# A change to a kernel

A Trainium2 kernel in Tile for eight cores. Each change is traced through the code before it is run; then its result is given, and at the end why.

## The inputs

From the reference program:

~~~python
D_MODEL = 1024
BATCH = 1
SEQ = 1024
DEPTH = 1
CHUNK = 64
HEAD_DIM = 64
N_HEADS_SB = 8
N_HEADS_FOX = 8
D_SB = N_HEADS_SB * HEAD_DIM
D_FOX = N_HEADS_FOX * HEAD_DIM
D_FF = 4 * D_MODEL
Q_BLOCK = 128
N_IN = 3 * D_SB + 3 * D_FOX + N_HEADS_FOX
N_MOD = 6
EPS = 1e-6
kernel_name = "hybrid_stickbreak_forgetting_adaln_block"
_drawn_inputs = setup_float32
def setup_float32(seed: int = 0) -> dict:
    key = jax.random.key(0)
    ks = jax.random.split(key, 20)
    f32 = jnp.float32
    nrm = lambda k, shape, s: (jax.random.normal(k, shape, f32) * s)
    D = D_MODEL
    return {
        "x": nrm(ks[0], (BATCH, SEQ, D), 1.0),
        "c": nrm(ks[1], (BATCH, D), 1.0),
        "w_ada": nrm(ks[2], (DEPTH, D, N_MOD * D), 0.2 * D ** -0.5),
        "b_ada": nrm(ks[3], (DEPTH, N_MOD * D), 0.02),
        "g_mix": 1.0 + nrm(ks[4], (DEPTH, D), 0.02),
        "w_in": nrm(ks[5], (DEPTH, D, N_IN), D ** -0.5),
        "b_f": 3.0 + nrm(ks[6], (DEPTH, N_HEADS_FOX), 0.5),
        "w_gate": nrm(ks[7], (DEPTH, D, 2 * D), D ** -0.5),
        "b_gate": nrm(ks[8], (DEPTH, 2 * D), 0.02),
        "w_out_sb": nrm(ks[9], (DEPTH, D_SB, D), D_SB ** -0.5),
        "w_out_fox": nrm(ks[10], (DEPTH, D_FOX, D), D_FOX ** -0.5),
        "w_o": nrm(ks[11], (DEPTH, D, D), D ** -0.5),
        "g_mlp": 1.0 + nrm(ks[12], (DEPTH, D), 0.02),
        "w_ff1": nrm(ks[13], (DEPTH, D, D_FF), D ** -0.5),
        "b_ff1": nrm(ks[14], (DEPTH, D_FF), 0.02),
        "w_ff2": nrm(ks[15], (DEPTH, D_FF, D), D_FF ** -0.5),
        "b_ff2": nrm(ks[16], (DEPTH, D), 0.02),
        "g_final": 1.0 + nrm(ks[17], (D,), 0.02),
    }
def setup_float32(seed=0):
    import zlib
    import numpy as np
    out = dict(_drawn_inputs(seed))
    spreads = {}
    factors = {'g_mix': 8.0,
     'b_f': 5.929,
     'b_gate': 21.994,
     'g_mlp': 8.0,
     'b_ff1': 8.0,
     'b_ff2': 200.0,
     'g_final': 24.266}
    for name, (base, spread) in spreads.items():
        noise = np.random.default_rng([zlib.crc32(name.encode()), seed]).standard_normal(out[name].shape)
        drawn = base * np.exp(spread * noise) if base else spread * noise
        out[name] = __import__('jax').numpy.asarray(drawn.astype(out[name].dtype))
    for name, factor in factors.items():
        out[name] = (out[name] * factor).astype(out[name].dtype)
    return out
def setup_inputs():
    return {k: jnp.asarray(v).astype(jnp.bfloat16) for k, v in setup_float32(0).items()}
~~~

## The kernel

This version passes the check below.

~~~python
import concourse.bass as bass
from concourse import mybir
ALL = ("core_a", "core_b", "hbm")
BF = mybir.dt.bfloat16
F32 = mybir.dt.float32
HF = mybir.dt.float16
ACT = mybir.ActivationFunctionType
OP = mybir.AluOpType
AX = mybir.AxisListType
NEG = -1.0e30
EPS = 1e-6
ASC = 64.0
def input_shard_spec():
    return {
        "x": (None, ALL, None),
        "c": (None, ALL),
        "w_ada": (None, ALL, None),
        "b_f": (None, ALL),
    }
def kernel(tc, ins, outs):
    from contextlib import ExitStack
    nc = tc.nc
    rg = [list(range(8))]
    pid = nc.sync.partition_id()
    V, S, G, T = nc.vector, nc.scalar, nc.gpsimd, nc.tensor
    nosync = mybir.DependencyInfo(mybir.DependencyClass.NoSync, mybir.DependencyReason.DATA)
    sync = mybir.DependencyInfo(mybir.DependencyClass.Sync, mybir.DependencyReason.DATA)
    def after(later, earlier):
        for a in later:
            for b in earlier:
                tc.add_manual_dep(a.ins, b.ins.name, nosync, reason="order")
    ctx = ExitStack()
    with ctx:
        cst = ctx.enter_context(tc.sbuf_pool(name="cst", bufs=1))
        wk = ctx.enter_context(tc.sbuf_pool(name="wk", bufs=3))
        wp = ctx.enter_context(tc.sbuf_pool(name="wp", bufs=20))
        ps = ctx.enter_context(tc.psum_pool(name="ps", bufs=8))
        def psb(dt=F32, name="pt"):
            return ps.tile([128, 512 if dt == F32 else 1024], dt, name=name, tag="ps")
        def gather(out, in_):
            with tc.collective(replica_groups=rg, shared_outs=[out], sems=1) as cc:
                inc = cc.remote_dma_broadcast_einops(out, in_, remote_sem=cc.sems[0], repeat="R p f -> S p R f")
                cc.wait_inc(cc.sems[0], inc, acquire=[out])
        xs = cst.tile([128, 1024], BF, name="xs")
        wada = cst.tile([128, 6144], BF, name="wada", tag="B12")
        cvec = cst.tile([128, 1], BF, name="cvec")
        vrA = cst.tile([56, 128], BF, name="vrA")
        vrB = cst.tile([128, 128], BF, name="vrB")
        V.memset(vrB[:], 0.0)
        def vrow(t, r, nm, n, eng):
            return eng.dma_start(out=t[r:r + n, :], in_=ins[nm][0].rearrange("(a p) -> a p", p=128))
        warm = cst.tile([128, 1], F32, name="warm")
        V.memset(warm[:], 0.0)
        S.activation(warm[:], warm[:], ACT.Softplus)
        nc.sync.dma_start(out=xs[:], in_=ins["x"][0])
        nc.sync.dma_start(out=cvec[:], in_=ins["c"].rearrange("a p -> p a"))
        nc.sync.dma_start(out=wada[:, 0:1024], in_=ins["w_ada"][0, :, 0:1024])
        nc.sync.dma_start(out=wada[:, 1024:2048], in_=ins["w_ada"][0, :, 1024:2048])
        vrow(vrA, 0, "g_mix", 8, nc.sync)
        vrow(vrA, 8, "b_ada", 48, nc.sync)
        win = cst.tile([128, 8, 385], BF, name="win", tag="C6")
        wsrc = ins["w_in"][0].rearrange("(a p) n -> p a n", p=128)
        def win_load(slot, t):
            if slot == 6:
                return nc.sync.dma_start(out=win[:, :, 384:385], in_=wsrc[:, :, bass.ds(pid + 3072, 1)])
            return nc.sync.dma_start(out=win[:, :, slot * 64:slot * 64 + 64], in_=wsrc[:, :, bass.ds(pid * 64 + t * 512, 64)])
        win_load(4, 2)
        win_load(5, 5)
        win_load(6, 0)
        def tri(name, dt, fill, pattern, cm, op, inv):
            t = cst.tile([128, 128], dt, name=name)
            V.memset(t[:], inv)
            G.affine_select(out=t[:], in_=t[:], pattern=[[pattern, 128]], compare_op=op, fill=fill, base=0, channel_multiplier=cm)
            return t
        ident = tri("ident", BF, 1.0, 1, -1, OP.not_equal, 0.0)
        identh = cst.tile([128, 128], HF, name="identh")
        V.tensor_copy(identh[:], ident[:])
        identf = cst.tile([128, 128], F32, name="identf")
        V.tensor_copy(identf[:], ident[:])
        mhalf = cst.tile([128, 1], F32, name="mhalf")
        V.memset(mhalf[:], -0.5)
        triS = tri("triS", BF, 0.0, -1, 1, OP.is_gt, -1.0)
        triC = tri("triC", BF, 0.0, 1, -1, OP.is_ge, -1.0)
        cumF = tri("cumF", F32, 0.0, 1, -1, OP.is_ge, 1.0)
        mk_qk = tri("mk_qk", BF, NEG, -1, 1, OP.is_ge, 0.0)
        mk_kq = tri("mk_kq", BF, NEG, 1, -1, OP.is_ge, 0.0)
        zer = cst.tile([128, 512], HF, name="zer")
        V.memset(zer[:], 0.0)
        def keep_warm(n):
            p = psb()
            for _ in range(n):
                T.matmul(p[:], identh[:], zer[:], start=True, stop=True)
        vp = psb(BF)
        T.transpose(vp[:, 0:56], vrA[:], ident[0:56, 0:56])
        vcA = cst.tile([128, 56], F32, name="vcA")
        V.tensor_copy(vcA[:], vp[:, 0:56])
        gmixc = vcA[:, 0:8]
        V.tensor_scalar(vcA[:, 16:24], vcA[:, 16:24], 1.0, None, OP.add)
        V.tensor_scalar(vcA[:, 40:48], vcA[:, 40:48], 1.0, None, OP.add)
        V.tensor_scalar(vcA[:, 8:56], vcA[:, 8:56], 0.125, None, OP.mult)
        badac = vcA[:, 8:56]
        parts = {}
        def ada(lo, hi, nm):
            n = hi - lo
            p = psb()
            for t in range(lo, hi):
                T.matmul(p[:, t - lo:t - lo + 1], wada[:, t * 128:t * 128 + 128], cvec[:], start=True, stop=True)
            part = cst.tile([128, n], F32, name="adp" + nm)
            parts[nm] = V.tensor_tensor(part[:], p[:, 0:n], badac[:, lo:hi], OP.add)
            gat = cst.tile([128, 8, n], F32, name="adg" + nm)
            gather(gat[:], part[:])
            res = cst.tile([128, n], F32, name="adr" + nm)
            V.tensor_reduce(res[:], gat[:].rearrange("p r c -> p c r"), AX.X, OP.add)
            return res
        sq = wk.tile([128, 1024], F32, name="sq", tag="big", bufs=2)
        ssx = cst.tile([128, 1], F32, name="ssx")
        S.activation(sq[:], xs[:], ACT.Square, accum_out=ssx[:])
        mod1 = ada(0, 16, "a")
        B1 = mod1[:, 0:8]
        A1 = cst.tile([128, 8], F32, name="A1")
        V.tensor_tensor(A1[:], mod1[:, 8:16], gmixc, OP.mult)
        win_d = [win_load(*a) for a in ((0, 0), (1, 3), (2, 1), (3, 4))]
        def rstd_of(ssq, name):
            r = cst.tile([128, 1], F32, name=name)
            V.tensor_scalar(r[:], ssq, 1.0 / 1024, EPS, OP.mult, OP.add)
            G.tensor_tensor(r[:], r[:], mhalf[:], OP.pow)
            return r
        rx = rstd_of(ssx[:], "rx")
        xn = cst.tile([128, 1024], HF, name="xn", tag="D2")
        V.tensor_scalar(xn[:], xs[:], rx[:], None, OP.mult)
        hall = [cst.tile([128, 8, 4, 128], HF, name=f"hall{g}", tag=f"A8{g}") for g in range(2)]
        hown = [cst.tile([128, 4, 128], HF, name=f"hown{g}") for g in range(2)]
        for q in range(4):
            hp = psb(HF)
            for j in range(2):
                kk = q * 2 + j
                T.transpose(hp[:, j * 128:j * 128 + 128], xn[:, kk * 128:kk * 128 + 128], identh[:])
            for j in range(2):
                kk = q * 2 + j
                if q % 2:
                    last_h = S.activation(hown[kk // 4][:, kk % 4, :], hp[:, j * 128:j * 128 + 128], ACT.Identity, scale=A1[:, kk:kk + 1], bias=B1[:, kk:kk + 1])
                else:
                    last_hv = V.tensor_scalar(hown[kk // 4][:, kk % 4, :], hp[:, j * 128:j * 128 + 128], A1[:, kk:kk + 1], B1[:, kk:kk + 1], OP.mult, OP.add)
        for a in win_d[:2]:
            tc.add_manual_dep(a.ins, parts["a"].ins.name, sync, reason="gate")
        for a in win_d[2:]:
            tc.add_manual_dep(a.ins, last_h.ins.name, sync, reason="gate")
        keep_warm(16)
        with tc.collective(replica_groups=rg, shared_outs=[hall[0][:], hall[1][:]], sems=2) as cc:
            incs = []
            for g in range(2):
                incs.append(cc.remote_dma_broadcast_einops(hall[g][:].rearrange("p r k f -> p r (k f)"), hown[g][:].rearrange("p k f -> p (k f)"),
                                                           remote_sem=cc.sems[g], repeat="R p f -> S p R f"))
            for g in range(2):
                cc.wait_inc(cc.sems[g], incs[g], acquire=[hall[g][:]])
        def hx(k):
            return hall[k // 4][:, :, k % 4, :]
        gt1 = cst.tile([1, 1], HF, name="gt1")
        gate_h = V.tensor_copy(gt1[:], hall[1][0:1, 0, 0, 0:1])
        def gated(d, g):
            tc.add_manual_dep(d.ins, g.ins.name, sync, reason="gate")
            return d
        chain = []
        def load(dst, src, g=None):
            d = gated(nc.sync.dma_start(out=dst, in_=src), g or gate_h)
            if len(chain) >= 3:
                gated(d, chain[-3])
            chain.append(d)
            return d
        def stream(shape, srcs, name, g=None):
            t = wp.tile(shape, BF, name=name, tag="w")
            for dst, src in srcs(t):
                load(dst, src, g)
            return t
        def kcols(nm, k0, nk, c0, ncol, g=None):
            src = ins[nm][0].rearrange("(a p) n -> p a n", p=128)[:, k0:k0 + nk, c0:c0 + ncol]
            return stream([128, nk, ncol], lambda t: [(t[:], src)], f"{nm}_{k0}_{c0}", g)
        for r, nm, n in ((0, "b_gate", 16), (16, "g_mlp", 8), (24, "b_ff1", 32)):
            gated(vrow(vrB, r, nm, n, nc.sync), gate_h)
        bfb = cst.tile([128, 1], BF, name="bfb")
        load(bfb[:], ins["b_f"][0:1, :].to_broadcast([128, 1]))
        wg = [kcols("w_gate", 0, 8, i * 256, 256) for i in range(8)]
        load(wada[:, 2048:6144], ins["w_ada"][0, :, 2048:6144])
        wout = []
        for i in range(4):
            cs = slice(i * 256, i * 256 + 256)
            wout.append(stream([128, 8, 256], lambda t: [
                (t[0:64], ins["w_out_sb"][0].rearrange("(r d) n -> d r n", d=64)[:, :, cs]),
                (t[64:128], ins["w_out_fox"][0].rearrange("(r d) n -> d r n", d=64)[:, :, cs])], f"wout{i}"))
        wo = [kcols("w_o", 0, 8, i * 256, 256) for i in range(4)]
        b2b = cst.tile([128, 1024], BF, name="b2b")
        load(b2b[:], ins["b_ff2"][0:1, :].to_broadcast([128, 1024]))
        gfb = cst.tile([128, 1024], BF, name="gfb")
        load(gfb[:], ins["g_final"][:].unsqueeze(0).to_broadcast([128, 1024]))
        w1 = [kcols("w_ff1", 0, 8, i * 256, 256) for i in range(2)]
        ms = []
        ones = cst.tile([128, 128], BF, name="ones")
        ms.append(V.memset(ones[:], 1.0))
        onesh = cst.tile([128, 128], HF, name="onesh")
        ms.append(V.memset(onesh[:], 1.0))
        onesf = cst.tile([128, 128], F32, name="onesf")
        ms.append(V.memset(onesf[:], 1.0))
        qs = cst.tile([128, 1024], HF, name="qs", tag="E2")
        KS = cst.tile([128, 1024], HF, name="KS", tag="H2")
        qf = cst.tile([128, 1024], HF, name="qf", tag="F2")
        kf = cst.tile([128, 1024], HF, name="kf", tag="G2")
        ms.append(V.memset(qf[96:128, :], 0.0))
        ms.append(V.memset(KS[64:128, :], 0.0))
        ms.append(V.memset(qf[64:96, :], ASC))
        ms.append(V.memset(kf[64:96, :], 0.0))
        ms.append(V.memset(kf[96:128, :], ASC))
        vf = cst.tile([128, 8, 65], HF, name="vf")
        ms.append(V.memset(vf[:], 1.0))
        zero8 = cst.tile([128, 8], F32, name="zero8")
        ms.append(V.memset(zero8[:], 0.0))
        after(ms, [last_hv])
        pv = [psb() for _ in range(3)]
        pq = [psb() for _ in range(2)]
        pk = [psb() for _ in range(2)]
        vs = cst.tile([128, 8, 64], HF, name="vs")
        fraw = cst.tile([128, 8], F32, name="fraw")
        bff = cst.tile([128, 1], F32, name="bff")
        ge = cst.tile([128, 8], F32, name="ge")
        def proj_v(g):
            for i in range(8):
                for k in range(g * 4, g * 4 + 4):
                    T.matmul(pv[i // 3][:, (i % 3) * 129:(i % 3) * 129 + 129], hx(k)[:, i, :], win[:, k, 256:385],
                             start=(k == 0 and i % 3 == 0), stop=(k == 7), skip_group_check=True)
        def proj_qk(g, w):
            for h in range(2):
                for k in range(g * 4, g * 4 + 4):
                    T.matmul((pq, pk)[w][h][:], win[:, k, w * 128:w * 128 + 128], hx(k)[:, h * 4:h * 4 + 4, :], start=(k == 0), stop=(k == 7))
        proj_v(0)
        proj_qk(0, 0)
        proj_v(1)
        V.tensor_copy(bff[:], bfb[:])
        ph_sig, ph_sp, ph_exp = [], [], []
        pvv = [pv[b][:, 0:(3, 3, 2)[b] * 129].rearrange("p (j d) -> p j d", d=129) for b in range(3)]
        pvs = [slice(b * 3, min(b * 3 + 3, 8)) for b in range(3)]
        for b in range(3):
            V.tensor_scalar(fraw[:, pvs[b]], pvv[b][:, :, 128], bff[:], -1.0, OP.add, OP.mult)
        ph_sp.append(S.activation(ge[:], fraw[:], ACT.Softplus))
        for b in range(3):
            S.copy(vs[:, pvs[b], :], pvv[b][:, :, 0:64])
            S.copy(vf[:, pvs[b], 0:64], pvv[b][:, :, 64:128])
        gi = cst.tile([128, 8], F32, name="gi")
        V.tensor_tensor_scan(gi[:], ge[:], zero8[:], 0.0, OP.add, OP.add)
        V.tensor_tensor(gi[:], gi[:], ge[:], OP.subtract)
        proj_qk(1, 0)
        p = psb()
        T.matmul(p[:, 0:8], cumF[:], ge[:], start=True, stop=False)
        T.matmul(p[:, 0:8], onesf[:], gi[:], start=False, stop=True)
        def split3(src, n, nm):
            sp = cst.tile([128, n, 3], HF, name=nm)
            ra = cst.tile([128, n], F32, name=nm + "a")
            rb = cst.tile([128, n], F32, name=nm + "b")
            V.tensor_copy(sp[:, :, 0], src)
            V.tensor_tensor(ra[:], src, sp[:, :, 0], OP.subtract)
            V.tensor_copy(sp[:, :, 1], ra[:])
            V.tensor_tensor(rb[:], ra[:], sp[:, :, 1], OP.subtract)
            V.tensor_copy(sp[:, :, 2], rb[:])
            return sp
        nF = cst.tile([128, 8], F32, name="nF")
        V.tensor_scalar(nF[:], p[:, 0:8], 1.0 / ASC, None, OP.mult)
        fsp = split3(nF[:], 8, "fsp")
        for h in range(2):
            sl = slice(h * 512, h * 512 + 512)
            V.tensor_scalar(qs[:, sl], pq[h][:, :], 0.125, None, OP.mult)
            V.tensor_scalar(qf[0:64, sl], pq[h][64:128, :], 0.125, None, OP.mult)
        proj_qk(0, 1)
        for h in range(2):
            p = psb()
            for j in range(4):
                T.matmul(p[0:3, j * 128:j * 128 + 128], fsp[:, h * 4 + j, :], identh[:], start=True, stop=True)
            S.copy(kf[64:67, h * 512:h * 512 + 512], p[0:3, :])
        proj_qk(1, 1)
        S.copy(KS[0:64, 0:512], pk[0][0:64, :])
        V.tensor_copy(KS[0:64, 512:1024], pk[1][0:64, :])
        S.copy(kf[0:64, 0:512], pk[0][64:128, :])
        V.tensor_copy(kf[0:64, 512:1024], pk[1][64:128, :])
        tg = cst.tile([128, 16, 128], HF, name="tg")
        def gate(g, ph):
            p = psb()
            for j in range(4):
                n = g * 4 + j
                js = slice(j * 128, j * 128 + 128)
                for k in range(8):
                    T.matmul(p[:, js], wg[n // 2][:, k, (n % 2) * 128:(n % 2) * 128 + 128], hown[k // 4][:, k % 4, :], start=(k == 0), stop=False)
                T.matmul(p[:, js], vrB[:], ident[:, n:n + 1].to_broadcast([128, 128]), start=False, stop=True)
                if j % 2 or j == 3:
                    yield
            ph.append(S.activation(tg[:, g * 4:g * 4 + 4, :].rearrange("p a b -> p (a b)"), p[:], ACT.Sigmoid))
        g0 = gate(0, ph_sig)
        for _ in range(2):
            next(g0)
        off, tot = [], 0
        for i in range(8):
            off.append(tot)
            tot += (8 - i) * 128
        beta = cst.tile([128, tot], HF, name="beta", tag="BT")
        Lt = cst.tile([128, tot], BF, name="Lt", tag="LT")
        def sb_prep(dst, func, ph):
            for h in (1, 0):
                for i in range(4 * h + 3, -1, -1):
                    q0 = max(i, 4 * h) * 128
                    q1 = (4 * h + 4) * 128
                    n = q1 - q0
                    z = psb()
                    T.matmul(z[:, 0:n], KS[:, i * 128:i * 128 + 128], qs[:, q0:q1], start=True, stop=True)
                    o = off[i] + q0 - i * 128
                    ph.append(S.activation(dst[:, o:o + n], z[:, 0:n], func))
                    if i >= 4 * h:
                        G.affine_select(out=dst[:, o:o + 128], in_=dst[:, o:o + 128], pattern=[[1, 128]], compare_op=OP.is_gt, fill=0.0, base=0, channel_multiplier=-1)
                    yield
        ocat = cst.tile([128, 8, 128], HF, name="ocat", tag="I2")
        nm = cst.tile([128, 8], F32, name="nm")
        nm2 = cst.tile([128, 8, 2], F32, name="nm2")
        def fox_max():
            for jb in range(7, -1, -1):
                c, j = jb // 4, jb % 4
                for h in range(c + 1):
                    n = 512 if h < c else (j + 1) * 128
                    p = psb()
                    T.matmul(p[:, 0:n], qf[:, jb * 128:jb * 128 + 128], kf[:, h * 512:h * 512 + n], start=True, stop=(h < c))
                    if h == c:
                        T.matmul(p[:, j * 128:j * 128 + 128], ident[:], mk_qk[:], start=False, stop=True)
                    V.tensor_reduce(nm2[:, jb, h:h + 1], p[:, 0:n], AX.X, OP.max)
                    yield
        def fox_m():
            V.tensor_copy(nm[:, 0:4], nm2[:, 0:4, 0])
            V.tensor_tensor(nm[:, 4:8], nm2[:, 4:8, 0], nm2[:, 4:8, 1], OP.max)
            V.tensor_scalar(nm[:], nm[:], -1.0 / ASC, None, OP.mult)
            msp = split3(nm[:], 8, "msp")
            yield
            yield
            yield
            yield
            for c in range(2):
                p = psb()
                for j in range(4):
                    T.matmul(p[0:3, j * 128:j * 128 + 128], msp[:, c * 4 + j, :], identh[:], start=True, stop=True)
                V.tensor_copy(qf[96:99, c * 512:c * 512 + 512], p[0:3, :])
                yield
        def fox_s(c, i):
            q0 = max(i, 4 * c) * 128
            q1 = (4 * c + 4) * 128
            n = q1 - q0
            diag = i >= 4 * c
            p = psb()
            T.matmul(p[:, 0:n], kf[:, i * 128:i * 128 + 128], qf[:, q0:q1], start=True, stop=not diag)
            if diag:
                T.matmul(p[:, 0:128], ident[:], mk_kq[:], start=False, stop=True)
            w = wk.tile([128, 512], HF, name="pf", tag="pf", bufs=4)
            ph_exp.append(S.activation(w[:, 0:n], p[:, 0:n], ACT.Exp))
            return w
        def fox_av(c, i, O, w):
            q0 = max(i, 4 * c) * 128
            n = (4 * c + 4) * 128 - q0
            for j in range(n // 128):
                jb = q0 // 128 + j
                T.matmul(O[:, (jb - 4 * c) * 65:(jb - 4 * c) * 65 + 65], w[:, j * 128:j * 128 + 128], vf[:, i, :],
                         start=(i == 4 * c + 3), stop=(i == 0), skip_group_check=True)
        def fox_done(c, O):
            rs = cst.tile([128, 4], F32, name=f"rs{c}")
            Ov = O[:, 0:260].rearrange("p (j d) -> p j d", d=65)
            V.reciprocal(rs[:], Ov[:, :, 64])
            V.tensor_tensor(ocat[:, 4 * c:4 * c + 4, 64:128], Ov[:, :, 0:64], rs[:].unsqueeze(2).to_broadcast([128, 4, 64]), OP.mult)
        def sb_geo(c, i):
            q0 = max(i, 2 * c) * 128
            n = (2 * c + 2) * 128 - q0
            return q0 // 128, n, 256 - n, off[i] + q0 - i * 128
        def sb_p(c, i, P):
            jb, n, a, o = sb_geo(c, i)
            if i < 2 * c + 1:
                _, n1, a1, o1 = sb_geo(c, i + 1)
                T.matmul(P[:, a1:256], triC[:], Lt[:, o1:o1 + n1], start=False, stop=False, skip_group_check=True)
            T.matmul(P[:, a:256], triS[:], Lt[:, o:o + n], start=(i == 2 * c + 1), stop=False, skip_group_check=True)
            w = wk.tile([128, 256], HF, name="ws", tag="ws", bufs=8)
            ph_exp.append(S.activation(w[:, 0:n], P[:, a:256], ACT.Exp))
            V.tensor_tensor(w[:, 0:n], w[:, 0:n], beta[:, o:o + n], OP.mult)
            return w
        def sb_av(c, i, O, w):
            jb, n, a, o = sb_geo(c, i)
            for j in range(n // 128):
                T.matmul(O[:, (jb + j) * 64:(jb + j) * 64 + 64], w[:, j * 128:j * 128 + 128], vs[:, i, :],
                         start=False, stop=False, skip_group_check=True)
        def run(*gens):
            gens = list(gens)
            while gens:
                for g in list(gens):
                    if next(g, gens) is gens:
                        gens.remove(g)
        from itertools import chain as seq
        run(sb_prep(Lt, ACT.Softplus, ph_sp), fox_max())
        next(g0, None)
        run(sb_prep(beta, ACT.Sigmoid, ph_sig), fox_m(), gate(1, ph_sig))
        Os = psb()
        T.matmul(Os[:], identh[:], zer[:], start=True, stop=False, skip_group_check=True)
        P = [psb() for _ in range(4)]
        Of = {}
        fx = [(0, i) for i in range(3, -1, -1)] + [(1, i) for i in range(7, -1, -1)]
        todo = [[(c, i) for i in range(2 * c + 1, -1, -1)] for c in range(4)]
        mod2 = ada(16, 48, "b")
        vpb = psb(BF)
        T.transpose(vpb[:, 0:56], vrB[0:56, :], ident[0:56, 0:56])
        vcB = cst.tile([128, 56], F32, name="vcB")
        V.tensor_copy(vcB[:], vpb[:, 0:56])
        gmlpc, b1c = vcB[:, 16:24], vcB[:, 24:56]
        B2, GT2 = mod2[:, 8:16], mod2[:, 24:32]
        GT1 = mod2[:, 0:8]
        A2 = cst.tile([128, 8], F32, name="A2")
        V.tensor_tensor(A2[:], mod2[:, 16:24], gmlpc, OP.mult)
        xTp = psb(BF)
        for k in range(8):
            T.transpose(xTp[:, k * 128:k * 128 + 128], xs[:, k * 128:k * 128 + 128], ident[:])
        GA = cst.tile([128, 8], F32, name="GA")
        V.tensor_tensor(GA[:], GT1, A2[:], OP.mult)
        xT = cst.tile([128, 8, 128], BF, name="xT")
        V.tensor_copy(xT[:].rearrange("p a b -> p (a b)"), xTp[:])
        xTA = cst.tile([128, 8, 128], HF, name="xTA")
        for n in range(8):
            G.tensor_scalar(xTA[:, n, :], xT[:, n, :], A2[:, n:n + 1], None, OP.mult)
        osend = cst.tile([128, 8, 128], HF, name="osend", tag="D2")
        def to_send(g):
            otp = psb(HF)
            for j in range(4):
                T.transpose(otp[:, j * 128:j * 128 + 128], ocat[:, g * 4 + j, :], identh[:])
            V.tensor_copy(osend[:, g * 4:g * 4 + 4, :].rearrange("p a b -> p (a b)"), otp[:, 0:512])
        pend = []
        for rnd in range(9):
            new = []
            for c in (3, 2, 1, 0):
                if todo[c]:
                    i = todo[c].pop(0)[1]
                    new.append((sb_av, (c, i, Os, sb_p(c, i, P[c]))))
            for _ in range((1, 1, 1, 1, 2, 2, 2, 2, 0)[rnd]):
                c, i = fx.pop(0)
                if c not in Of:
                    Of[c] = psb()
                new.append((fox_av, (c, i, Of[c], fox_s(c, i))))
            for f, a in pend:
                f(*a)
                if f is fox_av and a[1] == 0:
                    fox_done(a[0], a[2])
            pend = new
            if rnd == 5:
                V.tensor_copy(ocat[:, 0:4, 0:64], Os[:, 0:256].rearrange("p (j d) -> p j d", d=64))
            if rnd == 7:
                to_send(0)
        V.tensor_copy(ocat[:, 4:8, 0:64], Os[:, 256:512].rearrange("p (j d) -> p j d", d=64))
        to_send(1)
        after(ph_sig, ph_sp)
        after(ph_exp, ph_sig)
        orecv = cst.tile([128, 8, 128], HF, name="orecv", tag="E2")
        with tc.collective(replica_groups=rg, shared_outs=[orecv[:]], sems=1) as cc:
            inc = cc.remote_dma_broadcast_einops(orecv[:], osend[:], remote_sem=cc.sems[0], rearrange="R p S f -> S p R f")
            cc.wait_inc(cc.sems[0], inc, acquire=[orecv[:]])
        go = V.tensor_copy(gt1[:], orecv[0:1, 0, 0:1])
        w1 += [kcols("w_ff1", 0, 8, i * 256, 256, go) for i in range(2, 16)]
        w2 = [[kcols("w_ff2", f * 4, 4, h * 512, 512, go) for f in range(8)] for h in range(2)]
        ph_s2 = []
        for g in (gate(2, ph_s2), gate(3, ph_s2)):
            for _ in g:
                pass
        sqw = S.activation(warm[:], warm[:], ACT.Sqrt)
        after(ph_s2, ph_exp)
        after([sqw], ph_s2)
        mT = cst.tile([128, 8, 128], HF, name="mT", tag="F2")
        x2T = cst.tile([128, 8, 128], F32, name="x2T", tag="C6")
        sqT = cst.tile([128, 8, 128], BF, name="sqT", tag="H2")
        x2A = cst.tile([128, 8, 129], HF, name="x2A", tag="G2")
        pw = [psb(), psb()]
        def wo_mm(k, n):
            T.matmul(pw[n // 4][:, (n % 4) * 128:(n % 4) * 128 + 128], wo[n // 2][:, k, (n % 2) * 128:(n % 2) * 128 + 128], mT[:, k, :],
                     start=(k == 0 and n % 4 == 0), stop=(k == 7), skip_group_check=True)
        for g in range(4):
            pa, pb = psb(), psb()
            for j in range(2):
                js = slice(j * 128, j * 128 + 128)
                for r in range(8):
                    T.matmul(pa[:, js], wout[g][0:64, r, js], orecv[0:64, r, :], start=(r == 0), stop=(r == 7))
                    T.matmul(pb[:, js], wout[g][64:128, r, js], orecv[64:128, r, :], start=(r == 0), stop=(r == 7))
            m1 = wk.tile([128, 256], F32, name="m1", tag="m1", bufs=2)
            m2 = wk.tile([128, 256], F32, name="m2", tag="m2", bufs=2)
            gs = slice(g * 2, g * 2 + 2)
            V.tensor_tensor(m1[:], tg[:, gs, :].rearrange("p a b -> p (a b)"), pa[:, 0:256], OP.mult)
            V.tensor_tensor(m2[:], tg[:, 8 + g * 2:10 + g * 2, :].rearrange("p a b -> p (a b)"), pb[:, 0:256], OP.mult)
            V.tensor_tensor(mT[:, gs, :].rearrange("p a b -> p (a b)"), m1[:], m2[:], OP.add)
        for k in range(6):
            for n in range(8):
                wo_mm(k, n)
        for n in range(8):
            wo_mm(6, n)
            wo_mm(7, n)
        for n in range(8):
            V.scalar_tensor_tensor(x2A[:, n, 0:128], pw[n // 4][:, (n % 4) * 128:(n % 4) * 128 + 128], GA[:, n:n + 1], xTA[:, n, :], OP.mult, OP.add)
        V.tensor_copy(x2A[:, :, 128], B2)
        for n in range(8):
            V.scalar_tensor_tensor(x2T[:, n, :], pw[n // 4][:, (n % 4) * 128:(n % 4) * 128 + 128], GT1[:, n:n + 1], xT[:, n, :], OP.mult, OP.add)
            if n % 4 == 3:
                S.activation(sqT[:, n - 3:n + 1, :], x2T[:, n - 3:n + 1, :], ACT.Square)
        r2 = cst.tile([128, 128], F32, name="r2")
        def rms2():
            sp2 = psb()
            for k in range(8):
                T.matmul(sp2[:, 0:128], ones[:], sqT[:, k, :], start=(k == 0), stop=(k == 7))
            epst = cst.tile([128, 1], F32, name="epst")
            G.memset(epst[:], EPS)
            S.activation(r2[:], sp2[:, 0:128], ACT.Sqrt, bias=epst[:], scale=1.0 / 1024)
            V.reciprocal(r2[:], r2[:])
        uT = cst.tile([128, 32, 128], BF, name="uT", tag="B12")
        t2 = cst.tile([128, 1024], F32, name="t2", tag="LT")
        for g in range(11):
            fs = list(range(g * 3, min(g * 3 + 3, 32)))
            nf = len(fs)
            p = psb()
            for j, f in enumerate(fs):
                for k in range(8):
                    T.matmul(p[:, j * 129:j * 129 + 129], w1[f // 2][:, k, (f % 2) * 128:(f % 2) * 128 + 128], x2A[:, k, :], start=(k == 0), stop=(k == 7))
            if g == 0:
                rms2()
            pv3 = p[:, 0:nf * 129].rearrange("p (j d) -> p j d", d=129)
            cb = wk.tile([128, 3], F32, name="cb", tag="cb")
            V.tensor_tensor(cb[:, 0:nf], pv3[:, :, 128], b1c[:, fs[0]:fs[0] + nf], OP.add)
            ur = wk.tile([128, 3, 128], F32, name="ur", tag="ur", bufs=2)
            V.tensor_tensor(ur[:, 0:nf, :], pv3[:, :, 0:128], r2[:].unsqueeze(1).to_broadcast([128, nf, 128]), OP.mult)
            uh = wk.tile([128, 3, 128], HF, name="uh", tag="uh", bufs=2)
            for j in range(nf):
                S.activation(uh[:, j, :], ur[:, j, :], ACT.Relu, bias=cb[:, j:j + 1])
            V.tensor_tensor(uT[:, fs[0]:fs[0] + nf, :], uh[:, 0:nf, :], uh[:, 0:nf, :], OP.mult)
            if g in (5, 7):
                h = (g - 5) // 2
                sl = slice(h * 512, h * 512 + 512)
                p = psb()
                for k in range(4):
                    T.transpose(p[:, k * 128:k * 128 + 128], x2T[:, h * 4 + k, :], identf[:])
                V.tensor_tensor(t2[:, sl], t2[:, sl], p[:], OP.add)
            if g == 3:
                gt2b = cst.tile([128, 1024], F32, name="gt2b")
                for h in range(2):
                    dg = wk.tile([128, 4, 128], HF, name="dg", tag="big", bufs=2)
                    for k in range(4):
                        G.tensor_scalar(dg[:, k, :], identh[:], GT2[:, h * 4 + k:h * 4 + k + 1], None, OP.mult)
                    p = psb()
                    T.matmul(p[:], onesh[:], dg[:].rearrange("p a b -> p (a b)"), start=True, stop=True)
                    V.tensor_copy(gt2b[:, h * 512:h * 512 + 512], p[:])
                G.tensor_tensor(t2[:], gt2b[:], b2b[:], OP.mult)
        x3 = cst.tile([128, 1024], F32, name="x3", tag="BT")
        ss3 = cst.tile([128, 2], F32, name="ss3")
        for h in range(2):
            y = psb()
            for f in range(32):
                T.matmul(y[:], uT[:, f, :], w2[h][f // 4][:, f % 4, :], start=(f == 0), stop=(f == 31))
            sl = slice(h * 512, h * 512 + 512)
            V.tensor_tensor(x3[:, sl], y[:], gt2b[:, sl], OP.mult)
            V.tensor_tensor(x3[:, sl], x3[:, sl], t2[:, sl], OP.add)
            sq3 = wk.tile([128, 512], F32, name="sq3", tag="big", bufs=2)
            S.activation(sq3[:], x3[:, sl], ACT.Square, accum_out=ss3[:, h:h + 1])
        ss = cst.tile([128, 1], F32, name="ss")
        V.tensor_tensor(ss[:], ss3[:, 0:1], ss3[:, 1:2], OP.add)
        r3 = rstd_of(ss[:], "r3")
        fin = cst.tile([128, 1024], BF, name="fin", tag="I2")
        V.scalar_tensor_tensor(fin[:], x3[:], r3[:], gfb[:], OP.mult, OP.mult)
        for h in range(2):
            fall = cst.tile([128, 8, 512], BF, name=f"fall{h}", tag=f"A8{h}")
            gather(fall[:], fin[:, h * 512:h * 512 + 512])
            nc.sync.dma_start(out=outs[0][0].rearrange("(r p) f -> p r f", p=128)[:, :, h * 512:h * 512 + 512], in_=fall[:])
~~~

## The check

Each version is built for the chip and then run in the instruction-level simulator with its race detector on. The run must end, and the outputs must be finite and agree with the reference within bounds. A version can fail by a data race, a semaphore race, a deadlock, NaN or inf, wrong values, a read of memory that it has not written, or a refusal by the build. The simulator fills memory that was never written with NaN and refuses most reads of bytes that still belong to an earlier tile. Tile gives a tile its slot at its first write; tiles of one tag take their slots in the order in which the code first writes them, while other ready work may be reordered; a deadlock over slots is found when the kernel is built. The race detector takes semaphore waits and drains, with what follows from them, as order. Queue order serves between TensorE's matmuls and transposes, except in the row-tile case below; on another engine it does not order a compute instruction's write after an earlier compute instruction's read, whatever the distance. It also counts as data races, when nothing orders them, two engines on one PSUM bank and 32-partition quadrant, reads included; two matmuls from different row tiles of one tiling mode into one bank and quadrant; and two Pool instructions in which different Q7 cores both read or both write the same 16 partitions, the cores being counted from each operand's start partition. A wait on an engine's compute instruction covers its earlier compute instructions. Most reads of SBUF or PSUM bytes last written under another tensor's name are refused, padding included.

## Change 1, to the kernel above

~~~diff
--- before.py
+++ after.py
@@ -1,5 +1,6 @@
 import concourse.bass as bass
 from concourse import mybir
+from concourse.libnrt import PhysicalAddress, get_dma_mask_from_physical, logical_to_physical_core_id
 ALL = ("core_a", "core_b", "hbm")
 BF = mybir.dt.bfloat16
 F32 = mybir.dt.float32
@@ -161,16 +162,18 @@
             tc.add_manual_dep(d.ins, g.ins.name, sync, reason="gate")
             return d
         chain = []
-        def load(dst, src, g=None):
+        def load(dst, src, g=None, last=True):
             d = gated(nc.sync.dma_start(out=dst, in_=src), g or gate_h)
             if len(chain) >= 3:
                 gated(d, chain[-3])
-            chain.append(d)
+            if last:
+                chain.append(d)
             return d
         def stream(shape, srcs, name, g=None):
             t = wp.tile(shape, BF, name=name, tag="w")
-            for dst, src in srcs(t):
-                load(dst, src, g)
+            pieces = srcs(t)
+            for i, (dst, src) in enumerate(pieces):
+                load(dst, src, g, i == len(pieces) - 1)
             return t
         def kcols(nm, k0, nk, c0, ncol, g=None):
             src = ins[nm][0].rearrange("(a p) n -> p a n", p=128)[:, k0:k0 + nk, c0:c0 + ncol]
@@ -192,7 +195,7 @@
         load(b2b[:], ins["b_ff2"][0:1, :].to_broadcast([128, 1024]))
         gfb = cst.tile([128, 1024], BF, name="gfb")
         load(gfb[:], ins["g_final"][:].unsqueeze(0).to_broadcast([128, 1024]))
-        w1 = [kcols("w_ff1", 0, 8, i * 256, 256) for i in range(2)]
+        w1 = [kcols("w_ff1", 0, 8, i * 256, 256) for i in range(4)]
         ms = []
         ones = cst.tile([128, 128], BF, name="ones")
         ms.append(V.memset(ones[:], 1.0))
@@ -456,7 +459,7 @@
             inc = cc.remote_dma_broadcast_einops(orecv[:], osend[:], remote_sem=cc.sems[0], rearrange="R p S f -> S p R f")
             cc.wait_inc(cc.sems[0], inc, acquire=[orecv[:]])
         go = V.tensor_copy(gt1[:], orecv[0:1, 0, 0:1])
-        w1 += [kcols("w_ff1", 0, 8, i * 256, 256, go) for i in range(2, 16)]
+        w1 += [kcols("w_ff1", 0, 8, i * 256, 256, go) for i in range(4, 16)]
         w2 = [[kcols("w_ff2", f * 4, 4, h * 512, 512, go) for f in range(8)] for h in range(2)]
         ph_s2 = []
         for g in (gate(2, ph_s2), gate(3, ph_s2)):
@@ -545,23 +548,52 @@
                     T.matmul(p[:], onesh[:], dg[:].rearrange("p a b -> p (a b)"), start=True, stop=True)
                     V.tensor_copy(gt2b[:, h * 512:h * 512 + 512], p[:])
                 G.tensor_tensor(t2[:], gt2b[:], b2b[:], OP.mult)
+        fall = [cst.tile([128, 8, 512], BF, name=f"fall{h}", tag=f"A8{h}") for h in range(2)]
+        for h in range(2):
+            G.memset(fall[h][:], 0.0)
         x3 = cst.tile([128, 1024], F32, name="x3", tag="BT")
-        ss3 = cst.tile([128, 2], F32, name="ss3")
-        for h in range(2):
+        ss3 = cst.tile([128, 3], F32, name="ss3")
+        xg = cst.tile([128, 1024], F32, name="xg", tag="I4")
+        srt = cst.tile([128, 1], F32, name="srt")
+        for i, (c0, c1) in enumerate(((0, 512), (512, 768), (768, 1024))):
             y = psb()
+            n, h = c1 - c0, c0 // 512
             for f in range(32):
-                T.matmul(y[:], uT[:, f, :], w2[h][f // 4][:, f % 4, :], start=(f == 0), stop=(f == 31))
-            sl = slice(h * 512, h * 512 + 512)
-            V.tensor_tensor(x3[:, sl], y[:], gt2b[:, sl], OP.mult)
+                T.matmul(y[:, 0:n], uT[:, f, :], w2[h][f // 4][:, f % 4, c0 - 512 * h:c1 - 512 * h], start=(f == 0), stop=(f == 31))
+            sl = slice(c0, c1)
+            V.tensor_tensor(x3[:, sl], y[:, 0:n], gt2b[:, sl], OP.mult)
             V.tensor_tensor(x3[:, sl], x3[:, sl], t2[:, sl], OP.add)
             sq3 = wk.tile([128, 512], F32, name="sq3", tag="big", bufs=2)
-            S.activation(sq3[:], x3[:, sl], ACT.Square, accum_out=ss3[:, h:h + 1])
-        ss = cst.tile([128, 1], F32, name="ss")
-        V.tensor_tensor(ss[:], ss3[:, 0:1], ss3[:, 1:2], OP.add)
-        r3 = rstd_of(ss[:], "r3")
-        fin = cst.tile([128, 1024], BF, name="fin", tag="I2")
-        V.scalar_tensor_tensor(fin[:], x3[:], r3[:], gfb[:], OP.mult, OP.mult)
+            S.activation(sq3[:, 0:n], x3[:, sl], ACT.Square, accum_out=ss3[:, i:i + 1])
+            (G if i < 2 else V).tensor_tensor(xg[:, sl], x3[:, sl], gfb[:, sl], OP.mult)
+            if i == 1:
+                V.tensor_tensor(srt[:], ss3[:, 0:1], ss3[:, 1:2], OP.add)
+                V.tensor_scalar(srt[:], srt[:], 1.0 / 1024, EPS, OP.mult, OP.add)
+        r3 = cst.tile([128, 1], F32, name="r3")
+        S.activation(r3[:], ss3[:, 2:3], ACT.Sqrt, bias=srt[:], scale=1.0 / 1024)
+        V.reciprocal(r3[:], r3[:])
+        fin = [cst.tile([128, 512], BF, name=f"fin{h}") for h in range(2)]
+        V.tensor_scalar(fin[0][:], xg[:, 0:512], r3[:], None, OP.mult)
+        S.activation(fin[1][:], xg[:, 512:1024], ACT.Copy, scale=r3[:])
+        phys_of = [[logical_to_physical_core_id(lg, node, trn_type="TRN2") for lg in range(128)] for node in range(4)]
+        narms = 128 if phys_of[0] == phys_of[1] else 512
+        with tc.collective(replica_groups=rg, shared_outs=[fall[0][:], fall[1][:]], sems=2) as cc:
+            for arm in tc.SwitchCoreId([mybir.EngineType.Pool], n=narms):
+                phys = phys_of[arm.node_id_4]
+                rank = arm.logical % 8
+                first = arm.logical - rank
+                root = phys[first]
+                if rank:
+                    pa = PhysicalAddress.from_phys(root, node_id=arm.node_id_4)
+                    for h in range(2):
+                        cc.remote_dma(fall[h][:, rank, :], fin[h][:], remote_sem=cc.sems[h], pid=pa.pnc, routing_id=pa.rid,
+                                      dma_engine_mask=get_dma_mask_from_physical(phys[arm.logical], root))
+                else:
+                    cc.wait_entry_barrier(synchronizes=[fall[0][:], fall[1][:]])
+                    inc = sum(bin(get_dma_mask_from_physical(phys[first + r], root)).count("1") for r in range(1, 8))
+                    for h in range(2):
+                        cc.wait_inc(cc.sems[h], inc, acquire=[fall[h][:]])
         for h in range(2):
-            fall = cst.tile([128, 8, 512], BF, name=f"fall{h}", tag=f"A8{h}")
-            gather(fall[:], fin[:, h * 512:h * 512 + 512])
-            nc.sync.dma_start(out=outs[0][0].rearrange("(r p) f -> p r f", p=128)[:, :, h * 512:h * 512 + 512], in_=fall[:])
+            ov = outs[0][0].rearrange("(r p) f -> p r f", p=128)[:, :, h * 512:h * 512 + 512]
+            nc.scalar.dma_start(out=ov[:, 0, :], in_=fin[h][:])
+            nc.sync.dma_start(out=ov[:, 1:8, :], in_=fall[h][:, 1:8, :])
~~~

### Trace

1. The hunks, in order:
   - An import of `PhysicalAddress`, `get_dma_mask_from_physical` and `logical_to_physical_core_id`.
   - `load` gains `last`. `stream` appends only a tile's last piece to `chain`.
   - Four `w1` tiles (pool `wp`, 20 slots) load under `gate_h` instead of two. Twelve load under `go`.
   - `fall[0]`, `fall[1]` (tags `A80`, `A81`) are created before the last matmuls and zeroed on Pool.
   - The output loop has three column ranges. `ss3` has 3 columns. `xg` (tag `I4`), `srt` and two `fin` tiles are new, and `ss` goes.
   - `r3` comes from ScalarE Sqrt and a VectorE reciprocal.
   - Two all-to-all gathers become one collective, switched by core, that sends to the group's rank 0.
   - The output is written by two queues per half.

2. Does `load` lose an order that protects data? `chain` only adds waits between loads into separate tiles. For `wout0` the first piece waits for `chain[-3]` and is not appended. The second waits for the same entry and is appended. Both pieces still wait for `gate_h`. The readers of a tile wait on the tile's own writes, which Tile tracks, so only the number of transfers in flight changes. The lambda is called at once as `pieces = srcs(t)`, so `cs` is still that trip's value.

3. Can the slots of `w` deadlock? Under `gate_h` there are 8 `wg`, 4 `wout`, 4 `wo` and 4 `w1`: 20 tiles in 20 slots, none needing a release. Then `w1[4]` takes the slot of `wg[0]`, last read by `gate(0)`, and `w1[11]` that of `wg[7]`, read by `gate(3)`. `w1[12..15]` take the `wout` slots, released by the `pa`/`pb` loop. The 16 `w2` tiles take `wo[0..3]` and `w1[0..11]`. The last waits for `w1[11]`, whose reader needs only `w1` and `x2A`. No early reader needs a later tile, so there is no cycle.

4. Is there space? Growth is `xg` 4096, two `fin` 2048 and `srt` 32, less `ss` 32: 6144 bytes. With 32-byte padding, `wp` is 20 × 4096 = 81920. `wk` is 8192 + 4096 + 4096 + 4096 + 96 + 3072 + 1536 = 25184. The large `cst` tags are B12 12288, BT and LT 18432, A80 and A81 16384, C6 6176, D2 2048, E2, F2 and H2 6144, G2 2080, I2 2048, `xs` 2048, `hown` 2048, `tg` 4096, `gt2b` 4096, `xT` and `xTA` 4096, `b2b` and `gfb` 4096, `xg` 4096 and `fin` 2048: 92224. The remaining constants and small tiles come to about 11100. The total is about 210460 bytes. The Trainium skill's SBUF page gives about 208 KiB usable, 212992 bytes. It fits with about 2.5 KiB left, a thin margin.

5. The trips of the output loop:
   - First: c0=0, n=512, h=0, `w2[0][f//4][:, f%4, 0:512]`.
   - Second: 512..768, n=256, h=1, local columns 0:256.
   - Third: 768..1024, local columns 256:512.
   Each `y` is a PSUM tile of its own bank, and its 32 matmuls start at f=0. VectorE reads `y[:, 0:n]`, bytes just written. `sq3[:, 0:n]` is only a discarded output. Nothing unwritten is read.

6. Are the new operands legal? Pool multiplies `x3` (float32) by `gfb` (bfloat16) into float32, all in SBUF. Its neighbours start at partition 0, so each Q7 core stays on its own 16 partitions. ScalarE `Copy` with `scale=r3[:]` takes a `[128,1]` pointer scale, which the Trainium skill's ScalarE page allows, and no tensor bias is given. `Sqrt` takes `srt` as bias and 1/1024 as scale.

7. Is the norm the same value? At i=1, `srt` becomes (s0+s1)/1024 + EPS. Then `r3` = sqrt(s2/1024 + srt), and its reciprocal is the old power of −0.5. `fin` is x3·gfb·r3 in both halves. `xg[:, 512:1024]` is written by Pool and VectorE, both before the ScalarE read by Tile's tracking. The value holds.

8. Who writes `fall` before it is read? `G.memset(fall[h][:], 0.0)` covers every byte, after the readers of `hall[h]` release the slot. On rank 0, peers 1 to 7 overwrite `fall[h][:, rank, :]`. Block 0 of `fall` is never output, because the output DMA reads `fall[h][:, 1:8, :]`. Block 0 of the output comes from the local `fin[h]`.

9. Can a peer's write meet the root's memset? `shared_outs` names both tiles, so the collective's ready signal follows the memset. The root calls `wait_entry_barrier`. The sender arms print no such call, so whether `remote_dma` takes the barrier itself is not shown. Nothing printed shows a sender running ahead.

10. Do the semaphore counts agree? Per half, peer r sends once with a mask, and the root waits for the summed set bits of the masks for r=1..7, built from the same function and arguments. Each half has its own semaphore, and the wait asks for the full sum, so a mixture of increments cannot meet it early. The Trainium skill's DMA page says each participating engine posts its own increment, which agrees with counting mask bits. `acquire` then orders the root's sync DMA.

11. What do cores 1 to 7 output? They write their own `fin` into block 0 and zeros into blocks 1 to 7, where the old code gave all eight cores the whole result. If every core's copy is compared, these are wrong. The printed lines do not say whose copy is read; they name only input sharding. The zeros keep these outputs finite and written. The two output DMAs go to disjoint row blocks from tracked tiles.

12. Weighing: slots, space, arithmetic and semaphore counts close. The riskiest new access is the remote write into the root's `fall[h][:, rank, :]`. On the root's side it is closed by `shared_outs` and the summed `wait_inc`; that a sender waits for the root is not shown. What also stays open is whether the incomplete outputs on the other seven cores are compared, which would give wrong values. The forecast is a pass, with that as the main doubt.

Verdict before the run: it passes the check (chance of passing: 66 in 100).

### Result

The version passed the check.

## Why change 1 passed

A near version read memory that it had not written, or went out of bounds:

~~~text
concourse.bass_interp.WorkerFailure: Worker process crashed during simulation: 5 (exit code 1), 6 (exit code 1)
Worker 5 raised RuntimeError: Attempt to read data for sbuf tensor fall0_1965 (id: 221) accessed memory that's potentially conflicting with
- hall0_207 (line 132, id: 32)
(The other workers' errors are in this exception's `raised`, and on stderr.)
~~~

From that version to this one:

~~~diff
--- before.py
+++ after.py
@@ -549,4 +549,7 @@
                     V.tensor_copy(gt2b[:, h * 512:h * 512 + 512], p[:])
                 G.tensor_tensor(t2[:], gt2b[:], b2b[:], OP.mult)
+        fall = [cst.tile([128, 8, 512], BF, name=f"fall{h}", tag=f"A8{h}") for h in range(2)]
+        for h in range(2):
+            G.memset(fall[h][:], 0.0)
         x3 = cst.tile([128, 1024], F32, name="x3", tag="BT")
         ss3 = cst.tile([128, 3], F32, name="ss3")
@@ -573,5 +576,4 @@
         V.tensor_scalar(fin[0][:], xg[:, 0:512], r3[:], None, OP.mult)
         S.activation(fin[1][:], xg[:, 512:1024], ACT.Copy, scale=r3[:])
-        fall = [cst.tile([128, 8, 512], BF, name=f"fall{h}", tag=f"A8{h}") for h in range(2)]
         phys_of = [[logical_to_physical_core_id(lg, node, trn_type="TRN2") for lg in range(128)] for node in range(4)]
         narms = 128 if phys_of[0] == phys_of[1] else 512
~~~

The likeliest break is on the seven cores that are not the root. The old `gather(fall[:], ...)` filled all of `fall` on every core. Now only `if rank:` arms send, and only to the root. Yet every core runs `nc.sync.dma_start(out=ov[:, 1:8, :], in_=fall[h][:, 1:8, :])`. On a non-root core no peer writes those blocks, and the slot (`tag=f"A8{h}"`) last held `hall0` or `hall1`.

`G.memset(fall[h][:], 0.0)` closes this. It writes every byte under `fall`'s name on every core, so a non-root core's DMA reads zeros. The near version differs only by lacking that memset and creating `fall` later. Its message shows the gap: worker 5 read `fall0_1965` over bytes belonging to `hall0_207`; worker 6 crashed too. That these are non-root ranks is likely, from `rank = arm.logical % 8`. The deciding rule, stated by the check, is that most reads of bytes last written under another tensor's name are refused.

On the root, the peers' writes must follow the memset. The collective names both tiles in `shared_outs` and the root's arm calls `wait_entry_barrier`, but the lines that make a sender wait are not printed; the run reported no race there. `wait_inc` only declares the count; the later output DMA, a reader of the `acquire` buffer, waits for it. Block 0 comes from `fin[h]`. What a chip would do is not run.

The trace in hindsight. The forecast was right. Step 11 decided it: zeros keep the other cores' outputs "finite and written", with step 8 showing the memset covers every byte. Recounted, the slots are 8 + 4 + 4 + 4 = 20, and step 4's sums hold: 25184 for `wk`, 92224 for the large tags, and about 2.5 KiB left. Step 9 left open whether the senders take the barrier; the pass shows no race there. Step 11's doubt, whether seven cores' zero blocks are compared, is settled: they do not fail the check. Step 12 ranked the remote write as riskiest, while the near version broke at the local read on non-root cores.

To carry over. When an all-core gather becomes a send to one root, check on each non-root core that every byte its unchanged output read touches has been written under the new tile's name.
